# A change to a kernel

A Trainium2 kernel in Tile for eight cores. Each change is traced through the code before it is run; then its result is given, and at the end why.

## The inputs

From the reference program:

~~~python
D_MODEL = 2048
BATCH = 1
SEQ = 256
DEPTH = 2
N_HEADS = 16
HEAD_DIM = D_MODEL // N_HEADS
BRANCH = N_HEADS * HEAD_DIM
PLE_DIM = 256
ROPE_THETA = 10000.0
SB_Q_BLOCK = 128
MOBA_BLOCK = 256
MOBA_TOPK = 3
MOBA_Q_CHUNK = 64
N_A = DEPTH // 2
N_B = DEPTH - N_A
DEEPNORM_ALPHA = (2.0 * DEPTH) ** 0.25
DEEPNORM_BETA = (8.0 * DEPTH) ** -0.25
LN_EPS = 1e-5
NEG_BIG = -1e30
kernel_name = 'yoco_stickbreak_moba_hybrid'
_drawn_inputs = setup_float32
def setup_float32(seed: int = 0) -> dict:
    key = jax.random.key(0)
    ks = jax.random.split(key, 13)
    f32 = jnp.float32
    def nrm(k, shape, scale):
        return jax.random.normal(k, shape, f32) * scale
    return {
        'x': nrm(ks[0], (BATCH, SEQ, D_MODEL), 1.0),
        'p': nrm(ks[1], (DEPTH, BATCH, SEQ, PLE_DIM), 1.0),
        'w_in_a': nrm(ks[2], (N_A, D_MODEL, 4 * BRANCH), D_MODEL ** -0.5),
        'w_out_a': nrm(ks[3], (N_A, BRANCH, D_MODEL), BRANCH ** -0.5 * DEEPNORM_BETA),
        'w_kv': nrm(ks[4], (D_MODEL, 2 * BRANCH), D_MODEL ** -0.5),
        'ln_kv_g': 1.0 + nrm(ks[5], (D_MODEL,), 0.02),
        'ln_kv_b': nrm(ks[6], (D_MODEL,), 0.02),
        'w_in_b': nrm(ks[7], (N_B, D_MODEL, 2 * BRANCH), D_MODEL ** -0.5),
        'w_out_b': nrm(ks[8], (N_B, BRANCH, D_MODEL), BRANCH ** -0.5 * DEEPNORM_BETA),
        'ln_g': 1.0 + nrm(ks[9], (DEPTH, D_MODEL), 0.02),
        'ln_b': nrm(ks[10], (DEPTH, D_MODEL), 0.02),
        'w_ple': nrm(ks[11], (DEPTH, PLE_DIM, D_MODEL), PLE_DIM ** -0.5),
        'w_ple_gate': nrm(ks[12], (DEPTH, D_MODEL, D_MODEL), D_MODEL ** -0.5),
    }
def setup_float32(seed=0):
    import zlib
    import numpy as np
    out = dict(_drawn_inputs(seed))
    spreads = {}
    factors = {'ln_kv_g': 8.0, 'ln_kv_b': 8.0}
    for name, (base, spread) in spreads.items():
        noise = np.random.default_rng([zlib.crc32(name.encode()), seed]).standard_normal(out[name].shape)
        drawn = base * np.exp(spread * noise) if base else spread * noise
        out[name] = jnp.asarray(drawn.astype(out[name].dtype))
    for name, factor in factors.items():
        out[name] = (out[name] * factor).astype(out[name].dtype)
    return out
def setup_inputs():
    return {k: jnp.asarray(v).astype(jnp.bfloat16) for k, v in setup_float32(0).items()}
~~~

## The kernel

This version passes the check below.

~~~python
import math
import ml_dtypes
import numpy as np
from concourse import bass, mybir
BF = mybir.dt.bfloat16
F16 = mybir.dt.float16
F32 = mybir.dt.float32
AF = mybir.ActivationFunctionType
OP = mybir.AluOpType
AX = mybir.AxisListType
ET = mybir.EngineType
D = 2048
S = 256
KT = 16
NP = 4
ALPHA = math.sqrt(2.0)
EPS = 1e-5
SCALE = 1.0 / math.sqrt(128.0)
GROUPS = [list(range(8))]
CORES = ("core_a", "core_b", "hbm")
def input_shard_spec():
    col = (None, None, CORES)
    return {"w_out_a": col, "w_out_b": col, "w_ple_gate": col, "w_ple": col}
def _consts():
    i = np.arange(128)
    ident = np.eye(128, dtype=np.float32)
    past_bias = np.where(i[:, None] < i[None, :], 0.0, -1e30)
    causal_bias = np.where(i[None, :] <= i[:, None], 0.0, -1e30)
    uneg = np.where(i[:, None] >= i[None, :], -1.0, 0.0)
    half = 64
    inv = 10000.0 ** (-np.arange(half, dtype=np.float64) / half)
    ang = np.arange(S, dtype=np.float64)[None, :] * inv[:, None]
    cos = np.concatenate([np.cos(ang), np.cos(ang)], axis=0)
    sin = np.concatenate([np.sin(ang), -np.sin(ang)], axis=0)
    rest = np.concatenate([past_bias, causal_bias], axis=1)
    trig = np.concatenate([uneg, cos, sin], axis=1)
    to = lambda a, t: np.ascontiguousarray(a.astype(t))
    return to(ident, ml_dtypes.bfloat16), to(rest, ml_dtypes.bfloat16), to(trig, np.float16)
def kernel(tc, ins, outs):
    nc = tc.nc
    out = outs[0]
    V, A, P, T, SP = nc.vector, nc.scalar, nc.gpsimd, nc.tensor, nc.sync
    pid_sp = nc.sync.partition_id()
    pid_v = nc.vector.partition_id()
    A.preload_act_table_set("natural_log_exp_and_others")
    c_ident, c_rest, c_trig = _consts()
    d_ident = nc.inline_tensor(c_ident, name="c_ident")
    d_rest = nc.inline_tensor(c_rest, name="c_rest")
    d_trig = nc.inline_tensor(c_trig, name="c_trig")
    with (
        tc.sbuf_pool(name="big", bufs=1) as big,
        tc.sbuf_pool(name="work", bufs=2) as wk,
        tc.psum_pool(name="pmm", bufs=4) as pmm,
        tc.psum_pool(name="patt", bufs=2) as patt,
        tc.psum_pool(name="ptp", bufs=2) as ptp,
    ):
        ident = big.tile([128, 128], BF, name="ident")
        rest = big.tile([128, 256], BF, name="rest")
        trig = big.tile([128, 640], F16, name="trig")
        lnn = big.tile([96, 128], BF, name="lnn")
        xn = [[big.tile([128, 1024], BF, name=f"xn{h}{c}") for c in range(2)] for h in range(2)]
        pn = [big.tile([128, 2, 256], BF, name=f"pn{l}") for l in range(2)]
        A.dma_start(out=ident[:], in_=d_ident[:, :])
        def load_x(h):
            for c in range(2):
                SP.dma_start(
                    out=xn[h][c][:],
                    in_=ins["x"][0, h * 128 : (h + 1) * 128, c * 1024 : (c + 1) * 1024],
                )
        chain = []
        pending = []
        def load_w(name, src, tags=None):
            view = src.rearrange("(kt p) c -> p kt c", p=128)
            n = KT // NP
            tiles = []
            def piece(c):
                nm = f"{name}_{c}"
                t = big.tile([128, n, 256], BF, name=nm, tag=tags[c] if tags else nm)
                tiles.append(t)
                return SP.dma_start(out=t[:], in_=view[:, c * n : (c + 1) * n, :])
            pending.extend((piece, c) for c in range(NP))
            return lambda kt: tiles[kt // n][:, kt % n, :]
        def more(n, dep=None):
            for _ in range(n):
                piece, c = pending.pop(0)
                i = piece(c)
                if dep is not None:
                    after(i, dep)
                    dep = None
                if len(chain) >= 16:
                    after(i, chain[-3])
                chain.append(i)
        def after(inst, dep):
            tc.add_manual_dep(
                inst.ins,
                dep.ins.name,
                mybir.DependencyInfo(mybir.DependencyClass.Sync, mybir.DependencyReason.DATA),
                reason="keep the DMA queue short",
            )
        col = lambda j: bass.ds(pid_sp * 256 + D * j, 256)
        tags = lambda nm: [f"{nm}_{c}" for c in range(NP)]
        wa = {}
        load_x(0)
        wa["k"] = load_w("wak", ins["w_in_a"][0][:, col(1)])
        more(4)
        load_x(1)
        wa["q"] = load_w("waq", ins["w_in_a"][0][:, col(0)])
        wa["z"] = load_w("waz", ins["w_in_a"][0][:, col(3)])
        wa["v"] = load_w("wav", ins["w_in_a"][0][:, col(2)])
        more(12)
        wple = [big.tile([128, 2, 256], BF, name=f"wple{l}") for l in range(2)]
        gbb = big.tile([128, 2, 256], BF, name="gbb")
        small = [
            (rest[:], d_rest[:, :]),
            (trig[:], d_trig[:, :]),
            (lnn[0:32, :], ins["ln_g"].rearrange("l (a b) -> (l a) b", b=128)),
            (lnn[32:64, :], ins["ln_b"].rearrange("l (a b) -> (l a) b", b=128)),
            (lnn[64:80, :], ins["ln_kv_g"].rearrange("(a b) -> a b", b=128)),
            (lnn[80:96, :], ins["ln_kv_b"].rearrange("(a b) -> a b", b=128)),
            (pn[0][:], ins["p"][0, 0].rearrange("(h q) c -> q h c", q=128)),
            (wple[0][:], ins["w_ple"][0].rearrange("(kt p) c -> p kt c", p=128)),
            (pn[1][:], ins["p"][1, 0].rearrange("(h q) c -> q h c", q=128)),
            (wple[1][:], ins["w_ple"][1].rearrange("(kt p) c -> p kt c", p=128)),
        ]
        for n, nm in enumerate(("ln_g", "ln_b")):
            small.append((gbb[:, n, :], ins[nm][1:2, bass.ds(pid_sp * 256, 256)].to_broadcast([128, 256])))
        with tc.manual_schedule(engines={ET.Pool}):
            for n, (o_, i_) in enumerate(small[:8]):
                i = P.dma_start(out=o_, in_=i_)
                after(i, chain[(2, 4, 12, 12, 12, 12, 13, 13)[n]])
        wo = [None, None]
        wg = [None, None]
        wb = {}
        wo[0] = load_w("woa", ins["w_out_a"][0])
        wg[0] = load_w("wga", ins["w_ple_gate"][0])
        wb["q"] = load_w("wbq", ins["w_in_b"][0][:, col(0)])
        wb["z"] = load_w("wbz", ins["w_in_b"][0][:, col(1)], tags("waz"))
        wb["k"] = load_w("wbk", ins["w_kv"][:, col(0)], tags("waq"))
        wb["v"] = load_w("wbv", ins["w_kv"][:, col(1)], tags("wav"))
        wo[1] = load_w("wob", ins["w_out_b"][0], ("xn00", "xn01", "xn10", "xn11"))
        wg[1] = load_w("wgb", ins["w_ple_gate"][1], tags("wak"))
        more(10)
        marks = {}
        past2 = rest[:, 0:128].unsqueeze(1).to_broadcast([128, 2, 128])
        causal = rest[:, 128:256]
        uneg = trig[:, 0:128]
        cosT = trig[:, 128:384]
        sinT = trig[:, 384:640]
        identh_t = big.tile([128, 128], F16, name="identh")
        identh = identh_t[:]
        neg1 = big.tile([128, 128], F16, name="neg1")
        V.memset(neg1[:], -1.0)
        ones_bf = big.tile([128, 1], BF, name="ones_bf")
        V.memset(ones_bf[:], 1.0)
        eps = big.tile([128, 1], F32, name="eps")
        V.memset(eps[:], EPS)
        mean8 = big.tile([8, 128], F32, name="mean8")
        V.memset(mean8[:], 1.0 / D)
        gth = {}
        shared = []
        for nm in ("o0", "u0", "x", "xs", "o1", "u1"):
            for h in range(2):
                t = big.tile([128, 8, 2, 128], F16 if nm[0] == "x" else BF, name=f"g_{nm}{h}")
                gth[nm, h] = t
                shared.append(t[:])
        for nm in ("s0", "sx", "s1"):
            for h in range(2):
                t = big.tile([8, 256], F32, name=f"g_{nm}{h}")
                gth[nm, h] = t
                shared.append(t[:])
        for h in range(2):
            t = big.tile([128, 8, 256], BF, name=f"g_out{h}")
            gth["out", h] = t
            shared.append(t[:])
        with tc.collective(replica_groups=GROUPS, shared_outs=shared, sems=len(gth)) as cc:
            sem_of = {key: cc.sems[n] for n, key in enumerate(gth)}
            def exchange(nm, h, payload, pattern):
                dst = gth[nm, h]
                inc = cc.remote_dma_broadcast_einops(
                    dst[:], payload, remote_sem=sem_of[nm, h], repeat=pattern
                )
                cc.wait_inc(sem_of[nm, h], inc, acquire=[dst[:]])
            FULL = "R p j t -> S p R j t"
            STAT = "R p f -> S (R p) f"
            xT = [big.tile([128, KT, 128], BF, name=f"xT{h}") for h in range(2)]
            xloc = [big.tile([128, 2, 128], BF, name=f"xloc{h}") for h in range(2)]
            zeros = big.tile([128, 512], BF, name="zeros")
            def warm(n):
                ps = pmm.tile([128, 512], F32, name="mm")
                for _ in range(n):
                    T.matmul(ps[:], lhsT=zeros[:, 0:128], rhs=zeros[:], start=True, stop=True)
            def make_xT(h):
                for c in range(4):
                    ps = ptp.tile([128, 4, 128], BF, name="tp")
                    for n in range(4):
                        kt = c * 4 + n
                        T.transpose(ps[:, n, :], xn[h][kt // 8][:, (kt % 8) * 128 : (kt % 8 + 1) * 128], ident[:])
                    dst = xT[h][:, c * 4 : (c + 1) * 4, :]
                    if c % 2 == 0:
                        V.tensor_copy(out=dst, in_=ps[:])
                    else:
                        A.copy(out=dst, in_=ps[:])
                V.tensor_copy(out=xloc[h][:], in_=xT[h][:, bass.ds(pid_v * 2, 2), :])
            def lin_ct(act, w, ps, ct):
                for kt in range(KT):
                    T.matmul(
                        ps[ct][:],
                        lhsT=w(kt)[:, ct * 128 : (ct + 1) * 128],
                        rhs=act(kt),
                        start=kt == 0,
                        stop=kt == KT - 1,
                    )
            def lin_N(act, w, ps, part=None):
                for kt in range(KT) if part is None else range(part * 8, part * 8 + 8):
                    T.matmul(ps, lhsT=act(kt), rhs=w(kt), start=kt == 0, stop=kt == KT - 1)
            def ct_ps():
                return [pmm.tile([128, 128], F32, name="mm") for _ in range(2)]
            def new_ps():
                return pmm.tile([128, 2, 128], F32, name="mm")
            def finite_1p(e):
                V.tensor_scalar(out=e, in0=e, scalar1=1e30, scalar2=1.0, op0=OP.min, op1=OP.add)
            def sig_tail(e):
                finite_1p(e)
                A.activation(out=e, in_=e, func=AF.Ln)
                A.activation(out=e, in_=e, func=AF.Exp, scale=-1.0)
            def silu_T(ps, key):
                e = wk.tile([128, 2, 128], F32, name="sil_e", tag="tmp")
                z = wk.tile([128, 2, 128], F32, name="sz")
                for ct in range(2):
                    A.activation(out=e[:, ct, :], in_=ps[ct][:], func=AF.Exp, scale=-1.0)
                sig_tail(e[:])
                yield
                for ct in range(2):
                    V.tensor_tensor(out=z[:, ct, :], in0=ps[ct][:], in1=e[:, ct, :], op=OP.mult)
                sz[key] = z
                yield
            qT = [big.tile([128, 2, 128], BF, name=f"qT{h}") for h in range(2)]
            kT = [big.tile([128, 2, 128], BF, name=f"kT{h}") for h in range(2)]
            vv = [big.tile([128, 256], BF, name=f"vv{h}") for h in range(2)]
            sz = {}
            xact = lambda h: (lambda kt: xT[h][:, kt, :])
            def proj0_v(h):
                ps = new_ps()
                flat = ps[:].rearrange("p a b -> p (a b)")
                lin_N(xact(h), wa["v"], flat, 0)
                yield
                lin_N(xact(h), wa["v"], flat, 1)
                V.tensor_copy(out=vv[h][:], in_=flat)
                yield
            def proj0(nm, h):
                ps = ct_ps()
                for ct in range(2):
                    lin_ct(xact(h), wa[nm], ps, ct)
                    if nm == "k":
                        V.tensor_copy(out=kT[h][:, ct, :], in_=ps[ct][:])
                    elif nm == "q":
                        A.mul(out=qT[h][:, ct, :], in_=ps[ct][:], mul=SCALE)
                return ps
            def stick(h):
                nkb = h + 1
                zs = patt.tile([128, 2, 2, 128], F32, name="att")
                na = wk.tile([128, 2, 2, 128], F32, name="st_na")
                sp = wk.tile([128, 2, 2, 128], F16, name="st_sp")
                w = wk.tile([128, 2, 2, 128], BF, name="st_w")
                for kb in range(nkb):
                    for hd in range(2):
                        T.matmul(
                            zs[:, kb, hd, :],
                            lhsT=kT[kb][:, hd, :],
                            rhs=qT[h][:, hd, :],
                            start=kb == 0 and hd == 0,
                            stop=False,
                            skip_group_check=True,
                        )
                    if kb == h:
                        T.matmul(zs[:, kb], lhsT=ident[:], rhs=past2, start=False, stop=True, skip_group_check=True)
                yield
                zz = [zs[:, 0:nkb, hd, :] for hd in range(2)]
                nn = [na[:, 0:nkb, hd, :] for hd in range(2)]
                for hd in range(2):
                    V.tensor_scalar(out=nn[hd], in0=zz[hd], scalar1=60.0, scalar2=None, op0=OP.min)
                for hd in range(2):
                    A.activation(out=nn[hd], in_=nn[hd], func=AF.Exp)
                    A.activation(out=nn[hd], in_=nn[hd], func=AF.Ln, bias=1.0)
                    V.tensor_tensor(out=sp[:, 0:nkb, hd, :], in0=zz[hd], in1=nn[hd], op=OP.max)
                yield
                for hd in range(2):
                    for kb in range(nkb):
                        for jb in range(kb, nkb):
                            T.matmul(
                                zs[:, kb, hd, :],
                                lhsT=uneg if jb == kb else neg1[:],
                                rhs=sp[:, jb, hd, :],
                                start=False,
                                stop=jb == nkb - 1,
                                skip_group_check=True,
                            )
                for hd in range(2):
                    A.activation(out=w[:, 0:nkb, hd, :], in_=zz[hd], func=AF.Exp)
                yield
                o = attend(h, lambda kb: vv[kb], lambda kb, hd: w[:, kb, hd, :])
                yield
                gate_send("o0", h, o, sz[0, h])
                yield
            def attend(h, v_of, w_of):
                o = ptp.tile([128, 2, 128], F32, name="tp")
                for hd in range(2):
                    for kb in range(h + 1):
                        T.matmul(
                            o[:, hd, :],
                            lhsT=v_of(kb)[:, hd * 128 : (hd + 1) * 128],
                            rhs=w_of(kb, hd),
                            start=kb == 0,
                            stop=kb == h,
                        )
                return o
            def gate_send(nm, h, o, z):
                og = wk.tile([128, 2, 128], BF, name="og")
                V.tensor_tensor(out=og[:], in0=o[:], in1=z[:], op=OP.mult)
                exchange(nm, h, og[:], FULL)
            lnT = big.tile([128, 6, KT], F32, name="lnT")
            lnTb = big.tile([128, 6, KT], BF, name="lnTb")
            lnl = big.tile([128, 6, 2], F32, name="lnl")
            lng_a = big.tile([128, 2, 2], F32, name="lng_a")
            G0, G1, B0, B1, GK, BK = range(6)
            def ln_prep():
                ps = ptp.tile([128, 96], BF, name="tp")
                T.transpose(ps[:], lnn[:], ident[0:96, 0:96])
                V.tensor_copy(out=lnT[:].rearrange("p a b -> p (a b)"), in_=ps[:])
                V.tensor_copy(out=lnTb[:].rearrange("p a b -> p (a b)"), in_=ps[:])
                V.tensor_copy(out=lnl[:], in_=lnT[:, :, bass.ds(pid_v * 2, 2)])
                V.tensor_scalar(out=lng_a[:], in0=lnl[:, 0:2, :], scalar1=ALPHA, scalar2=None, op0=OP.mult)
            ple0 = [big.tile([128, 2, 128], F32, name=f"ple0_{h}") for h in range(2)]
            ple1 = [big.tile([128, 256], F32, name=f"ple1_{h}") for h in range(2)]
            pT = [big.tile([128, 2, S], BF, name=f"pT{l}") for l in range(2)]
            def ple_T(l):
                ps = ptp.tile([128, 2, 2, 128], BF, name="tp")
                for h in range(2):
                    for c in range(2):
                        T.transpose(ps[:, c, h, :], pn[l][:, h, c * 128 : (c + 1) * 128], ident[:])
                V.tensor_copy(out=pT[l][:].rearrange("p a b -> p (a b)"), in_=ps[:].rearrange("p a b c -> p (a b c)"))
            def ple_prep(l):
                for h in range(2):
                    ps = new_ps()
                    tok = slice(h * 128, (h + 1) * 128)
                    flat = ps[:].rearrange("p a b -> p (a b)")
                    if l == 1:
                        for kt in range(2):
                            T.matmul(
                                flat, lhsT=pT[1][:, kt, tok], rhs=wple[1][:, kt, :], start=kt == 0, stop=kt == 1
                            )
                        A.copy(out=ple1[h][:], in_=flat)
                        continue
                    for ct in range(2):
                        for kt in range(2):
                            T.matmul(
                                ps[:, ct, :],
                                lhsT=wple[0][:, kt, ct * 128 : (ct + 1) * 128],
                                rhs=pT[0][:, kt, tok],
                                start=kt == 0,
                                stop=kt == 1,
                            )
                    A.copy(out=ple0[h][:], in_=ps[:])
            def resid(nm, l, h, res):
                gres = wk.tile([128, 2, 128], F32, name="gres")
                for ct in range(2):
                    V.tensor_scalar(
                        out=gres[:, ct, :], in0=res[:, ct, :], scalar1=lng_a[:, l, ct : ct + 1], scalar2=None, op0=OP.mult
                    )
                ps = ct_ps()
                src = gth[nm, h]
                act = lambda kt: src[:, kt // 2, kt % 2, :]
                u = wk.tile([128, 2, 128], F32, name="u")
                ub = wk.tile([128, 2, 2, 128], BF, name="ub")
                uu[l, h] = u
                ug = wk.tile([128, 2, 128], BF, name="ug")
                for ct in range(2):
                    lin_ct(act, wo[l], ps, ct)
                    marks["u", l, h, ct] = V.scalar_tensor_tensor(
                        out=ug[:, ct, :],
                        in0=ps[ct][:],
                        scalar=lnl[:, G0 + l, ct : ct + 1],
                        in1=gres[:, ct, :],
                        op0=OP.mult,
                        op1=OP.add,
                    )
                    if ct == 0:
                        yield
                exchange(f"u{l}", h, ug[:], FULL)
                for ct in range(2):
                    V.scalar_tensor_tensor(
                        out=ub[:, ct, 0, :], in0=res[:, ct, :], scalar=ALPHA, in1=ps[ct][:], op0=OP.mult, op1=OP.add
                    )
                    A.activation(out=ub[:, ct, 1, :], in_=ub[:, ct, 0, :], func=AF.Square)
                for ct in range(2):
                    if l == 1:
                        V.scalar_tensor_tensor(
                            out=u[:, ct, :],
                            in0=ps[ct][:],
                            scalar=lnl[:, G1, ct : ct + 1],
                            in1=gres[:, ct, :],
                            op0=OP.mult,
                            op1=OP.add,
                        )
                        continue
                    V.scalar_tensor_tensor(
                        out=u[:, ct, :], in0=res[:, ct, :], scalar=ALPHA, in1=ps[ct][:], op0=OP.mult, op1=OP.add
                    )
                yield
                yield from send_stats(f"s{l}", h, ub)
            def send_stats(nm, h, ub):
                ps = ptp.tile([1, 256], F32, name="tp")
                for ct in range(2):
                    T.matmul(
                        ps[:],
                        lhsT=ones_bf[:],
                        rhs=ub[:, ct].rearrange("p a b -> p (a b)"),
                        start=ct == 0,
                        stop=ct == 1,
                    )
                st = wk.tile([1, 256], F32, name="st")
                marks[nm, h] = A.copy(out=st[:], in_=ps[:])
                exchange(nm, h, st[:], STAT)
                yield
            def stats_bc(nm, h):
                ps = ptp.tile([128, 2, 128], F32, name="tp")
                T.matmul(ps[:].rearrange("p a b -> p (a b)"), lhsT=mean8[:], rhs=gth[nm, h][:], start=True, stop=True)
                mr = wk.tile([128, 2, 128], F32, name="mr")
                sq = wk.tile([128, 128], F32, name="msq")
                A.activation(out=sq[:], in_=ps[:, 0, :], func=AF.Square)
                V.tensor_copy(out=mr[:, 0, :], in_=ps[:, 0, :])
                V.tensor_tensor(out=sq[:], in0=ps[:, 1, :], in1=sq[:], op=OP.subtract)
                A.activation(out=sq[:], in_=sq[:], func=AF.Ln, bias=eps[:])
                A.activation(out=mr[:, 1, :], in_=sq[:], func=AF.Exp, scale=-0.5)
                return mr
            def normed(src, mr, gi, bi, name, dt):
                t = wk.tile([128, 2, 128], F32, name="nrm")
                mu = mr[:, 0:1, :].to_broadcast([128, 2, 128])
                rs = mr[:, 1:2, :].to_broadcast([128, 2, 128])
                V.tensor_tensor(out=t[:], in0=src[:], in1=mu, op=OP.subtract)
                V.tensor_tensor(out=t[:], in0=t[:], in1=rs, op=OP.mult)
                o = wk.tile([128, 2, 128], dt, name=name)
                for ct in range(2):
                    A.activation(
                        out=o[:, ct, :],
                        in_=t[:, ct, :],
                        func=AF.Identity,
                        scale=lnl[:, gi, ct : ct + 1],
                        bias=lnl[:, bi, ct : ct + 1],
                    )
                return o
            cd0 = big.tile([128, 2, 2], F32, name="cd0")
            def first_gate_sums():
                ps = ptp.tile([128, 2, 2], F32, name="tp")
                for ct in range(2):
                    for kt in range(KT):
                        T.matmul(
                            ps[:, ct, :],
                            lhsT=wg[0](kt)[:, ct * 128 : (ct + 1) * 128],
                            rhs=lnTb[:, G0 : B1 : 2, kt],
                            start=kt == 0,
                            stop=kt == KT - 1,
                        )
                V.tensor_scalar(out=cd0[:], in0=ps[:], scalar1=-1.0, scalar2=None, op0=OP.mult)
            x2 = [None, None]
            uu = {}
            class Gate0:
                def __init__(self, h):
                    self.h = h
                    self.ps = ct_ps()
                def ct(self, ct):
                    src = gth["u0", self.h]
                    lin_ct(lambda kt: src[:, kt // 2, kt % 2, :], wg[0], self.ps, ct)
                def stats(self):
                    self.mr = stats_bc("s0", self.h)
                    self.nr = wk.tile([128, 2, 128], F32, name="nrm")
                    mu = self.mr[:, 0:1, :].to_broadcast([128, 2, 128])
                    V.tensor_tensor(out=self.nr[:], in0=uu[0, self.h][:], in1=mu, op=OP.subtract)
                def epi(self):
                    self.epi1()
                    self.epi2()
                def epi1(self):
                    h, ps, mr, nr = self.h, self.ps, self.mr, self.nr
                    t = wk.tile([128, 2, 128], F32, name="ga_t", tag="tmp")
                    xb = wk.tile([128, 2, 128], F16, name="x2b")
                    x1 = wk.tile([128, 2, 128], F32, name="x1")
                    cts = [t[:, ct, :] for ct in range(2)]
                    rs = mr[:, 1:2, :].to_broadcast([128, 2, 128])
                    for ct in range(2):
                        V.scalar_tensor_tensor(
                            out=cts[ct], in0=mr[:, 0, :], scalar=cd0[:, ct, 0:1], in1=ps[ct][:], op0=OP.mult, op1=OP.add
                        )
                    for ct in range(2):
                        V.tensor_tensor(out=cts[ct], in0=cts[ct], in1=mr[:, 1, :], op=OP.mult)
                        A.activation(out=cts[ct], in_=cts[ct], func=AF.Exp, scale=-1.0, bias=cd0[:, ct, 1:2])
                    V.tensor_tensor(out=nr[:], in0=nr[:], in1=rs, op=OP.mult)
                    for tt in cts:
                        finite_1p(tt)
                        A.activation(out=tt, in_=tt, func=AF.Ln)
                    self.rest = (h, nr, t, xb, x1, cts)
                def epi2(self):
                    h, nr, t, xb, x1, cts = self.rest
                    for ct in range(2):
                        V.tensor_scalar(
                            out=x1[:, ct, :],
                            in0=nr[:, ct, :],
                            scalar1=lnl[:, G0, ct : ct + 1],
                            scalar2=lnl[:, B0, ct : ct + 1],
                            op0=OP.mult,
                            op1=OP.add,
                        )
                    for tt in cts:
                        A.activation(out=tt, in_=tt, func=AF.Exp, scale=-1.0)
                    for ct in range(2):
                        V.tensor_tensor(out=cts[ct], in0=cts[ct], in1=ple0[h][:, ct, :], op=OP.mult)
                    for ct in range(2):
                        V.tensor_tensor(out=xb[:, ct, :], in0=cts[ct], in1=x1[:, ct, :], op=OP.add)
                    exchange("x", h, xb[:], FULL)
                    ub = wk.tile([128, 2, 2, 128], BF, name="ub")
                    self.sx = send_stats("sx", h, ub)
                    V.tensor_copy(out=ub[:, :, 0, :], in_=xb[:])
                    A.activation(out=ub[:, :, 1, :], in_=xb[:], func=AF.Square)
                    xf = wk.tile([128, 2, 128], F32, name="x2f")
                    V.tensor_tensor(out=xf[:], in0=t[:], in1=x1[:], op=OP.add)
                    x2[h] = xf
            xs_mr = {}
            def xs_stats(h):
                xs_mr[h] = stats_bc("sx", h)
            def xs_send(h):
                xs = normed(x2[h], xs_mr[h], GK, BK, "xsb", F16)
                exchange("xs", h, xs[:], FULL)
            k1 = [big.tile([128, 2, 128], F16, name=f"k1{h}") for h in range(2)]
            q1 = [big.tile([128, 2, 128], F16, name=f"q1{h}") for h in range(2)]
            v1 = [big.tile([128, 256], F16, name=f"v1{h}") for h in range(2)]
            def rope(ps, h, dst, scale):
                raw = wk.tile([128, 2, 128], F16, name="rp_raw")
                for ct in range(2):
                    A.mul(out=raw[:, ct, :], in_=ps[ct][:], mul=scale)
                tok = slice(h * 128, (h + 1) * 128)
                cs = cosT[:, tok].unsqueeze(1)
                m1 = wk.tile([128, 2, 128], F16, name="rp_m1")
                m2 = wk.tile([128, 2, 128], F16, name="rp_m2")
                V.tensor_tensor(out=m1[:], in0=raw[:], in1=cs.to_broadcast([128, 2, 128]), op=OP.mult)
                for a, b in ((0, 64), (64, 0)):
                    V.tensor_tensor(
                        out=m2[b : b + 64],
                        in0=raw[a : a + 64],
                        in1=sinT[a : a + 64, tok].unsqueeze(1).to_broadcast([64, 2, 128]),
                        op=OP.mult,
                    )
                V.tensor_tensor(out=dst, in0=m1[:], in1=m2[:], op=OP.add)
            def proj1(nm, h):
                src = gth["x" if nm in "qz" else "xs", h]
                act = lambda kt: src[:, kt // 2, kt % 2, :]
                if nm == "v":
                    ps = new_ps()
                    flat = ps[:].rearrange("p a b -> p (a b)")
                    lin_N(act, wb["v"], flat)
                    A.copy(out=v1[h][:], in_=flat)
                    yield
                    return
                ps = ct_ps()
                lin_ct(act, wb[nm], ps, 0)
                yield
                lin_ct(act, wb[nm], ps, 1)
                if nm == "z":
                    zg = silu_T(ps, (1, h))
                    next(zg)
                    next(zg)
                else:
                    rope(ps, h, (q1 if nm == "q" else k1)[h][:], SCALE if nm == "q" else 1.0)
                yield
            def attn1(h):
                nk = (h + 1) * 128
                sc = []
                for hd in range(2):
                    t = patt.tile([128, 256], F32, name="att")
                    sc.append(t)
                    for kb in range(h + 1):
                        T.matmul(
                            t[:, kb * 128 : (kb + 1) * 128],
                            lhsT=q1[h][:, hd, :],
                            rhs=k1[kb][:, hd, :],
                            start=kb == 0,
                            stop=False,
                            skip_group_check=True,
                        )
                    T.matmul(
                        t[:, h * 128 : nk], lhsT=ident[:], rhs=causal, start=False, stop=True, skip_group_check=True
                    )
                pe = [wk.tile([128, 256], F16, name=f"pe{hd}") for hd in range(2)]
                pb = [wk.tile([128, 256], F16, name=f"pb{hd}") for hd in range(2)]
                m = [wk.tile([128, 1], F32, name=f"mx{hd}") for hd in range(2)]
                zs = [wk.tile([128, 1], F32, name=f"zs{hd}") for hd in range(2)]
                pt = [wk.tile([128, 2, 128], F16, name=f"pt{hd}") for hd in range(2)]
                for hd in range(2):
                    V.tensor_reduce(out=m[hd][:], in_=sc[hd][:, 0:nk], axis=AX.X, op=OP.max, negate=True)
                    A.activation(
                        out=pe[hd][:, 0:nk], in_=sc[hd][:, 0:nk], func=AF.Exp, bias=m[hd][:], accum_out=zs[hd][:]
                    )
                for hd in range(2):
                    V.reciprocal(out=zs[hd][:], in_=zs[hd][:])
                    V.tensor_scalar(
                        out=pb[hd][:, 0:nk], in0=pe[hd][:, 0:nk], scalar1=zs[hd][:], scalar2=None, op0=OP.mult
                    )
                yield
                for hd in range(2):
                    tp = ptp.tile([128, 2, 128], F16, name="tp")
                    for kb in range(h + 1):
                        T.transpose(tp[:, kb, :], pb[hd][:, kb * 128 : (kb + 1) * 128], identh)
                    if hd == 0:
                        V.tensor_copy(out=pt[hd][:, 0 : h + 1, :], in_=tp[:, 0 : h + 1, :])
                    else:
                        A.copy(out=pt[hd][:, 0 : h + 1, :], in_=tp[:, 0 : h + 1, :])
                yield
                o = attend(h, lambda kb: v1[kb], lambda kb, hd: pt[hd][:, kb, :])
                gate_send("o1", h, o, sz[1, h])
                yield
            cdb = big.tile([128, 2, 256], F32, name="cdb")
            identf = big.tile([128, 128], F32, name="identf")
            def second_gate_sums():
                ps = ptp.tile([128, 2, 2], F32, name="tp")
                for ct in range(2):
                    for kt in range(KT):
                        T.matmul(
                            ps[:, ct, :],
                            lhsT=wg[1](kt)[:, ct * 128 : (ct + 1) * 128],
                            rhs=lnTb[:, G1 : B1 + 1 : 2, kt],
                            start=kt == 0,
                            stop=kt == KT - 1,
                        )
                hi = big.tile([128, 2, 2], BF, name="cd_hi")
                lo = big.tile([128, 2, 2], BF, name="cd_lo")
                V.tensor_copy(out=hi[:], in_=ps[:])
                V.tensor_tensor(out=lo[:], in0=ps[:], in1=hi[:], op=OP.subtract)
                yield
                ps = ptp.tile([128, 2, 256], F32, name="tp")
                for n in range(2):
                    for ct in range(2):
                        for part in (hi, lo):
                            T.matmul(
                                ps[:, n, ct * 128 : (ct + 1) * 128],
                                lhsT=part[:, ct, n : n + 1].to_broadcast([128, 128]),
                                rhs=ident[:],
                                start=n == 0 and ct == 0 and part is hi,
                                stop=part is lo,
                                skip_group_check=True,
                            )
                A.copy(out=cdb[:], in_=ps[:])
                yield
            class Last:
                def __init__(self, h):
                    self.h = h
                    src = gth["u1", h]
                    self.act = lambda kt: src[:, kt // 2, kt % 2, :]
                def turn(self):
                    u = uu[1, self.h]
                    self.uT = patt.tile([128, 256], F32, name="att")
                    for ct in range(2):
                        T.transpose(self.uT[:, ct * 128 : (ct + 1) * 128], u[:, ct, :], identf[:])
                def stats(self):
                    st = gth["s1", self.h]
                    cols = ptp.tile([128, 2], F32, name="tp")
                    for n in range(2):
                        T.matmul(
                            cols[:, n : n + 1],
                            lhsT=st[:, n * 128 : (n + 1) * 128],
                            rhs=mean8[:, 0:1],
                            start=True,
                            stop=True,
                        )
                    nmu, var, rstd, nrstd, std, nmr = (wk.tile([128, 1], F32, name=f"mv{n}") for n in range(6))
                    self.m2 = wk.tile([128, 256], F32, name="fm2", tag="x1")
                    self.x1 = wk.tile([128, 256], F32, name="fx1", tag="nrm")
                    self.nrstd = nrstd
                    A.activation(out=var[:], in_=cols[:, 0:1], func=AF.Square)
                    V.tensor_scalar(out=nmu[:], in0=cols[:, 0:1], scalar1=-1.0, scalar2=None, op0=OP.mult)
                    V.tensor_tensor(out=var[:], in0=cols[:, 1:2], in1=var[:], op=OP.subtract)
                    A.activation(out=var[:], in_=var[:], func=AF.Ln, bias=eps[:])
                    A.activation(out=rstd[:], in_=var[:], func=AF.Exp, scale=-0.5)
                    A.activation(out=std[:], in_=var[:], func=AF.Exp, scale=0.5)
                    V.tensor_scalar(out=self.m2[:], in0=cdb[:, 0, :], scalar1=nmu[:], scalar2=None, op0=OP.mult)
                    V.tensor_tensor(out=nmr[:], in0=nmu[:], in1=rstd[:], op=OP.mult)
                    V.tensor_scalar(out=nrstd[:], in0=rstd[:], scalar1=-1.0, scalar2=None, op0=OP.mult)
                    V.scalar_tensor_tensor(
                        out=self.m2[:], in0=cdb[:, 1, :], scalar=std[:], in1=self.m2[:], op0=OP.mult, op1=OP.add
                    )
                    V.scalar_tensor_tensor(
                        out=self.x1[:], in0=gbb[:, 0, :], scalar=nmr[:], in1=gbb[:, 1, :], op0=OP.mult, op1=OP.add
                    )
                    V.scalar_tensor_tensor(
                        out=self.x1[:], in0=self.uT[:], scalar=rstd[:], in1=self.x1[:], op0=OP.mult, op1=OP.add
                    )
                def gate(self, part):
                    if part == 0:
                        self.ps = new_ps()
                        self.flat = self.ps[:].rearrange("p a b -> p (a b)")
                    lin_N(self.act, wg[1], self.flat, part)
                def epi1(self):
                    t = wk.tile([128, 256], F32, name="ft", tag="tmp")
                    self.t = [t[:, c * 128 : (c + 1) * 128] for c in range(2)]
                    for c in range(2):
                        cs = slice(c * 128, (c + 1) * 128)
                        V.tensor_tensor(out=self.t[c], in0=self.flat[:, cs], in1=self.m2[:, cs], op=OP.add)
                        A.activation(out=self.t[c], in_=self.t[c], func=AF.Exp, scale=self.nrstd[:])
                    for t in self.t:
                        finite_1p(t)
                        A.activation(out=t, in_=t, func=AF.Ln)
                def epi2(self):
                    h = self.h
                    ob = wk.tile([128, 256], BF, name="ob")
                    for t in self.t:
                        A.activation(out=t, in_=t, func=AF.Exp, scale=-1.0)
                    for c in range(2):
                        cs = slice(c * 128, (c + 1) * 128)
                        V.tensor_tensor(out=self.t[c], in0=self.t[c], in1=ple1[h][:, cs], op=OP.mult)
                    for c in range(2):
                        cs = slice(c * 128, (c + 1) * 128)
                        V.tensor_tensor(out=ob[:, cs], in0=self.t[c], in1=self.x1[:, cs], op=OP.add)
                    exchange("out", h, ob[:], "R p f -> S p R f")
                    SP.dma_start(
                        out=out[0, h * 128 : (h + 1) * 128, :].rearrange("p (r c) -> p r c", r=8),
                        in_=gth["out", h][:],
                    )
            with tc.manual_schedule(engines={ET.Pool, ET.SP, ET.PE, ET.DVE, ET.Activation}):
                V.memset(zeros[:], 0.0)
                warm(4)
                make_xT(0)
                proj0("k", 0)
                make_xT(1)
                V.tensor_copy(out=identf[:], in_=ident[:])
                V.tensor_copy(out=identh, in_=ident[:])
                proj0("k", 1)
                proj0("q", 0)
                sa, sb = stick(0), stick(1)
                proj0("q", 1)
                next(sa)
                next(sa)
                z = silu_T(proj0("z", 0), (0, 0))
                next(sa)
                next(z)
                next(z)
                v = proj0_v(0)
                next(v)
                next(v)
                next(sb)
                next(sa)
                next(sa)
                next(sb)
                ln_prep()
                z = silu_T(proj0("z", 1), (0, 1))
                v = proj0_v(1)
                next(v)
                next(sb)
                next(z)
                ple_T(0)
                next(v)
                next(z)
                next(sb)
                next(sb)
                ra, rb = resid("o0", 0, 0, xloc[0]), resid("o0", 0, 1, xloc[1])
                next(ra)
                next(ra)
                more(5, marks["u", 0, 0, 0])
                first_gate_sums()
                next(ra)
                ple_prep(0)
                next(rb)
                next(rb)
                more(4, marks["u", 0, 1, 0])
                for o_, i_ in small[8:10]:
                    SP.dma_start(out=o_, in_=i_)
                more(1)
                ga, gb = Gate0(0), Gate0(1)
                ga.ct(0)
                next(rb)
                ga.stats()
                ga.ct(1)
                ga.epi()
                gb.ct(0)
                gb.ct(1)
                next(ga.sx)
                gb.stats()
                more(3, marks["sx", 0])
                gb.epi1()
                ple_T(1)
                ple_prep(1)
                warm(2)
                qa, za, ka, va = (proj1(nm, 0) for nm in "qzkv")
                qb, zb, kb, vb = (proj1(nm, 1) for nm in "qzkv")
                next(qa)
                xs_stats(0)
                gb.epi2()
                xs_send(0)
                next(qa)
                next(za)
                next(gb.sx)
                more(len(pending), marks["sx", 1])
                for o_, i_ in small[10:]:
                    after(SP.dma_start(out=o_, in_=i_), chain[-1])
                next(za)
                next(qb)
                next(qb)
                xs_stats(1)
                xs_send(1)
                next(ka)
                next(ka)
                next(va)
                aa, ab = attn1(0), attn1(1)
                next(aa)
                next(kb)
                next(aa)
                next(kb)
                next(aa)
                next(zb)
                next(ab)
                next(zb)
                next(vb)
                ra, rb = resid("o1", 1, 0, x2[0]), resid("o1", 1, 1, x2[1])
                next(ab)
                next(ra)
                next(ab)
                next(ra)
                la, lb = Last(0), Last(1)
                sg = second_gate_sums()
                next(sg)
                next(ra)
                next(sg)
                la.turn()
                next(rb)
                next(rb)
                la.stats()
                la.gate(0)
                next(rb)
                la.gate(1)
                la.epi1()
                lb.turn()
                lb.stats()
                la.epi2()
                lb.gate(0)
                lb.gate(1)
                lb.epi1()
                lb.epi2()
~~~

## The check

Each version is built for the chip and then run in the instruction-level simulator with its race detector on. The run must end, and the outputs must be finite and agree with the reference within bounds. A version can fail by a data race, a semaphore race, a deadlock, NaN or inf, wrong values, a read of memory that it has not written, or a refusal by the build. The simulator fills memory that was never written with NaN and refuses most reads of bytes that still belong to an earlier tile. Tile gives a tile its slot at its first write; tiles of one tag take their slots in the order in which the code first writes them, while other ready work may be reordered; a deadlock over slots is found when the kernel is built.

## Change 1, to the kernel above

~~~diff
--- before.py
+++ after.py
@@ -125,9 +125,9 @@
         for n, nm in enumerate(("ln_g", "ln_b")):
             small.append((gbb[:, n, :], ins[nm][1:2, bass.ds(pid_sp * 256, 256)].to_broadcast([128, 256])))
         with tc.manual_schedule(engines={ET.Pool}):
-            for n, (o_, i_) in enumerate(small[:8]):
+            for n, (o_, i_) in enumerate(small[:10]):
                 i = P.dma_start(out=o_, in_=i_)
-                after(i, chain[(2, 4, 12, 12, 12, 12, 13, 13)[n]])
+                after(i, chain[(2, 4, 12, 12, 12, 12, 13, 13, 15, 15)[n]])
         wo = [None, None]
         wg = [None, None]
         wb = {}
@@ -341,7 +341,7 @@
                 V.tensor_copy(out=pT[l][:].rearrange("p a b -> p (a b)"), in_=ps[:].rearrange("p a b c -> p (a b c)"))
             def ple_prep(l):
                 for h in range(2):
-                    ps = new_ps()
+                    ps = patt.tile([128, 2, 128], F32, name="att")
                     tok = slice(h * 128, (h + 1) * 128)
                     flat = ps[:].rearrange("p a b -> p (a b)")
                     if l == 1:
@@ -475,7 +475,7 @@
                     self.mr = stats_bc("s0", self.h)
                     self.nr = wk.tile([128, 2, 128], F32, name="nrm")
                     mu = self.mr[:, 0:1, :].to_broadcast([128, 2, 128])
-                    V.tensor_tensor(out=self.nr[:], in0=uu[0, self.h][:], in1=mu, op=OP.subtract)
+                    P.tensor_tensor(out=self.nr[:], in0=uu[0, self.h][:], in1=mu, op=OP.subtract)
                 def epi(self):
                     self.epi1()
                     self.epi2()
@@ -493,15 +493,9 @@
                     for ct in range(2):
                         V.tensor_tensor(out=cts[ct], in0=cts[ct], in1=mr[:, 1, :], op=OP.mult)
                         A.activation(out=cts[ct], in_=cts[ct], func=AF.Exp, scale=-1.0, bias=cd0[:, ct, 1:2])
-                    V.tensor_tensor(out=nr[:], in0=nr[:], in1=rs, op=OP.mult)
-                    for tt in cts:
-                        finite_1p(tt)
-                        A.activation(out=tt, in_=tt, func=AF.Ln)
-                    self.rest = (h, nr, t, xb, x1, cts)
-                def epi2(self):
-                    h, nr, t, xb, x1, cts = self.rest
+                    P.tensor_tensor(out=nr[:], in0=nr[:], in1=rs, op=OP.mult)
                     for ct in range(2):
-                        V.tensor_scalar(
+                        P.tensor_scalar(
                             out=x1[:, ct, :],
                             in0=nr[:, ct, :],
                             scalar1=lnl[:, G0, ct : ct + 1],
@@ -509,6 +503,12 @@
                             op0=OP.mult,
                             op1=OP.add,
                         )
+                    for tt in cts:
+                        finite_1p(tt)
+                        A.activation(out=tt, in_=tt, func=AF.Ln)
+                    self.rest = (h, nr, t, xb, x1, cts)
+                def epi2(self):
+                    h, nr, t, xb, x1, cts = self.rest
                     for tt in cts:
                         A.activation(out=tt, in_=tt, func=AF.Exp, scale=-1.0)
                     for ct in range(2):
@@ -685,10 +685,10 @@
                     V.scalar_tensor_tensor(
                         out=self.m2[:], in0=cdb[:, 1, :], scalar=std[:], in1=self.m2[:], op0=OP.mult, op1=OP.add
                     )
-                    V.scalar_tensor_tensor(
+                    P.scalar_tensor_tensor(
                         out=self.x1[:], in0=gbb[:, 0, :], scalar=nmr[:], in1=gbb[:, 1, :], op0=OP.mult, op1=OP.add
                     )
-                    V.scalar_tensor_tensor(
+                    P.scalar_tensor_tensor(
                         out=self.x1[:], in0=self.uT[:], scalar=rstd[:], in1=self.x1[:], op0=OP.mult, op1=OP.add
                     )
                 def gate(self, part):
@@ -754,8 +754,10 @@
                 next(sb)
                 next(z)
                 ple_T(0)
+                ple_T(1)
                 next(v)
                 next(z)
+                ple_prep(1)
                 next(sb)
                 next(sb)
                 ra, rb = resid("o0", 0, 0, xloc[0]), resid("o0", 0, 1, xloc[1])
@@ -768,41 +770,37 @@
                 next(rb)
                 next(rb)
                 more(4, marks["u", 0, 1, 0])
-                for o_, i_ in small[8:10]:
-                    SP.dma_start(out=o_, in_=i_)
                 more(1)
                 ga, gb = Gate0(0), Gate0(1)
                 ga.ct(0)
                 next(rb)
                 ga.stats()
                 ga.ct(1)
-                ga.epi()
                 gb.ct(0)
+                ga.epi1()
+                gb.stats()
+                ga.epi2()
                 gb.ct(1)
                 next(ga.sx)
-                gb.stats()
                 more(3, marks["sx", 0])
                 gb.epi1()
-                ple_T(1)
-                ple_prep(1)
-                warm(2)
+                gb.epi2()
                 qa, za, ka, va = (proj1(nm, 0) for nm in "qzkv")
                 qb, zb, kb, vb = (proj1(nm, 1) for nm in "qzkv")
                 next(qa)
+                next(gb.sx)
                 xs_stats(0)
-                gb.epi2()
                 xs_send(0)
-                next(qa)
-                next(za)
-                next(gb.sx)
                 more(len(pending), marks["sx", 1])
                 for o_, i_ in small[10:]:
                     after(SP.dma_start(out=o_, in_=i_), chain[-1])
+                next(qa)
+                next(za)
+                xs_stats(1)
+                xs_send(1)
                 next(za)
                 next(qb)
                 next(qb)
-                xs_stats(1)
-                xs_send(1)
                 next(ka)
                 next(ka)
                 next(va)
@@ -810,8 +808,8 @@
                 next(aa)
                 next(kb)
                 next(aa)
+                next(aa)
                 next(kb)
-                next(aa)
                 next(zb)
                 next(ab)
                 next(zb)
~~~

### Trace

1. The hunks in order.
 - Pool DMA loop: `small[:8]` becomes `small[:10]`; `pn[1]` and `wple[1]` load from Pool after `chain[15]`.
 - `ple_prep`: its PSUM tile moves from pool `pmm` tag `mm` to pool `patt` tag `att`, 1 KiB per partition.
 - `Gate0.stats`: the `nr` subtract moves from V to P.
 - `epi1`: the `nr` multiply and the `x1` `tensor_scalar` move to P, the latter out of `epi2`.
 - `Last.stats`: two `scalar_tensor_tensor` into `self.x1` move to P.
 - Main order: `ple_T(1)` and `ple_prep(1)` move early; SP loads of `small[8:10]` go; `ga`/`gb`, `xs`, `aa`/`kb` steps are reordered; `warm(2)` goes.

2. Pool DMA hunk. Is `chain[15]` defined? `more(4)` and `more(12)` precede the loop, so `chain` has 16 entries, 0 to 15. The tuple has ten values for n = 0..9. `small` holds ten entries before the two `gbb` appends, twelve in all, so `[:10]` is rest, trig, four lnn, pn0, wple0, pn1, wple1, and `small[10:]` is still the two `gbb` rows. Each destination is written exactly once. Closed.

3. `ple_prep` in `patt`. The pool has 2 buffers; tag `att` is also used by `stick` (`zs`), `attn1` and `Last.turn`. PSUM totals stay 4 + 2 + 2 = 8 banks. The first new use is `ple_prep(1)`, between `next(z)` and `next(sb)`. Which `att` tiles are live there? `stick(0)`'s `zs` was first written at the first `next(sa)`, and `sa` takes five steps: two, one, then two before `sb`'s second. Its last reader is the Exp of step 3. `stick(1)`'s `zs` takes slot 2 at the first `next(sb)`. Steps of `sb` so far: `next(sb)`, `next(sb)`, then `next(sb)` after `proj0_v(1)`'s first half. That third step issues the final Exp reads of `zs`. So `ple_prep(1)` tile h=0 takes `sa`'s slot and h=1 takes `sb`'s slot, both with every accessor already issued. `next(sb)` four and five use `ptp` and the SBUF `w`. No cycle. `A.copy` into `ple1[h]` drains each tile.

4. Does `ple_prep(1)` find its operands written? `pT[1]` comes from `ple_T(1)`, just before; it transposes `pn[1]`, loaded by Pool. The Pool DMA waits on `chain[15]`, an SP load issued before any compute. `more(10)` adds loads whose `after` uses `chain[-3]`, independent of PE. No wait on PE closes a loop. `ple_prep(0)` later uses `att` while no other `att` tile is live. `ptp` for `ple_T(1)`: `ple_T(0)`'s tile is copied by V at once; `stats`, `attend` tiles come in order. Between `ple_T(1)` and `next(sb)` no `ptp` tile waits on a later instruction. Closed.

5. `Gate0.stats` on P. Operands: `self.nr` (SBUF F32), `uu[0,h]` (SBUF `wk`), `mr` (SBUF `wk`, broadcast). No PSUM operand. Legal. `epi1`: `nr`, `rs` SBUF; `x1`, `lnl` columns SBUF. Legal as well. Tile inserts the cross-engine semaphores V to P and P to V.

6. `wk` slots, bufs 2, under the new order `ga.stats, ga.ct(1), gb.ct(0), ga.epi1, gb.stats, ga.epi2, gb.ct(1), next(ga.sx), gb.epi1, gb.epi2`. Tag `nrm`: ga.nr, gb.nr, then `normed`'s t in `xs_send(0)`: ga.nr's last reader is P's `x1`, issued in `ga.epi1`. Tag `tmp`: ga_t, gb_t; prior were `sil_e`. ga_t's last read is `xf` in `ga.epi2`; gb_t takes the other slot. Tag `mr`: ga, gb, then `xs_stats(0)`: ga's last reader is in `epi1`. Tag `ub`: `resid` uses two; ga.epi2's `ub` takes ra's, whose statistics matmul ran at ra's third `next`; gb.epi2's takes rb's, whose statistics ran at rb's third, before `ga.stats`. Both closed. But `send_stats("sx", h, ub)` is a generator: `next(ga.sx)` runs after `ub` is filled; `next(gb.sx)` runs after `gb.epi2`. Closed. `x2f`: two tiles, both kept until `resid` layer 1. `x1`: two, then `fm2` by tag, released by then.

7. `ct_ps` tiles in `pmm`, 4 slots: `Gate0.__init__` only names tiles; slots come at first write. ga.ct(0), ga.ct(1), gb.ct(0), gb.ct(1) take four. Before them rb's two tiles must be read: `ga.ct(0)` is before `next(rb)`, whose third step only sends statistics; rb's second step issued all V reads of `ps`. Then `qa`'s first step needs ga's tile, read by V in `ga.epi1`, before it. Though `gb.ct(0)` now precedes `ga.epi1`, no slot beyond four is needed. Closed.

8. xs order: `next(qa)` takes one `mm`, `next(gb.sx)`, then `xs_stats(0)` reads `gth["sx",0]`, sent by `next(ga.sx)`. `xs_stats(1)` after `next(gb.sx)`. `marks["sx",1]` is set before `more(len(pending), ...)`. `next(ka)` reads `xs` 0, sent earlier. In attention, `next(aa)` three reads `v1[0]`, written by `next(va)`, and `sz[1,0]` from `next(za)`. `next(kb)` two completes `k1[1]` before `next(ab)`. Closed.

9. `Last.stats` on P. First op: `gbb` and `nmr` in SBUF, `x1` SBUF. Legal. Second op reads `in0=self.uT[:]`. Where is `uT`? `turn` says `self.uT = patt.tile([128, 256], F32, name="att")`, and `patt` is `tc.psum_pool(name="patt", bufs=2)`. So a GpSimd instruction takes a PSUM operand. The Trainium skill's PSUM page says GpSimd cannot touch PSUM and that such an op fails the compiler back end's verifier. Could the engine be reassigned? The call is `P.scalar_tensor_tensor` with `P = nc.gpsimd`, explicit, not an any-engine op. No SBUF copy of `uT` is made. The operand stays illegal for both `la` and `lb`.

10. Weighing. The reorderings, slot reuse and early layer-1 projection close. The PSUM read from GpSimd is certain on every schedule and is met at build, before any run. The forecast is that the build refuses the kernel at the `P.scalar_tensor_tensor` whose `in0` is `self.uT`.

Verdict before the run: the build refuses it (chance of passing: 3 in 100).

### Result

The version was refused by the build.

~~~text
ValueError: I-1625: Engine Pool is invalid for TensorScalarPtr instruction. Must be DVE. A scalar_tensor_tensor runs only on the Vector engine (DVE), and the compiler refuses the program. Use nc.vector.scalar_tensor_tensor
~~~

## Trying a fix

The message says that a scalar_tensor_tensor, built as TensorScalarPtr, runs only on DVE and that Pool is invalid for it. Change 1 turned two such calls in `Last.stats` from `V` into `P`, and they are the only `P.scalar_tensor_tensor` calls. Both are refused by opcode alone, so step 9 was wrong to call the first legal because its operands are in SBUF. The message names no PSUM operand, but the second call has the further fault found in step 9: `self.uT` comes from `patt`. A repair that keeps both calls as scalar_tensor_tensor has to give them an engine that has the operation and, for the second, access to PSUM; `V` supplies both. The `tensor_tensor` and `tensor_scalar` calls moved to `P` in `Gate0` read SBUF only and are another kind of call, so they stay.

~~~diff
--- before.py
+++ after.py
@@ -686,8 +686,8 @@
                         out=self.m2[:], in0=cdb[:, 1, :], scalar=std[:], in1=self.m2[:], op0=OP.mult, op1=OP.add
                     )
-                    P.scalar_tensor_tensor(
+                    V.scalar_tensor_tensor(
                         out=self.x1[:], in0=gbb[:, 0, :], scalar=nmr[:], in1=gbb[:, 1, :], op0=OP.mult, op1=OP.add
                     )
-                    P.scalar_tensor_tensor(
+                    V.scalar_tensor_tensor(
                         out=self.x1[:], in0=self.uT[:], scalar=rstd[:], in1=self.x1[:], op0=OP.mult, op1=OP.add
                     )
~~~

No scalar_tensor_tensor is left on Pool, and `self.uT` is read from PSUM by the Vector engine. Both calls are as in the passing kernel, so they bring no new space or slot need. The rest of the change now meets the build and the run for the first time: four `mm` slots and two `att` slots suffice on a recount, and each exchange precedes its reader. The remaining risk is a refusal of the Pool `tensor_scalar` with two pointer scalars. A pass is likely. Chance of passing: 86 in 100.

The patched version passed the check.

The pass bears out that the build's refusal lay in these two calls, though it does not show at which of them the build stopped, and that the remaining hunks hold together under the check; no hunk was tested alone, and the patched version was not run on a chip. The patch cures the fault and adds no order beyond the passing kernel's in these lines. It gives up the move of both `self.x1` calls to GpSimd and keeps the rest of the change.

## Why change 1 failed

The rule that decides the case comes from the build's own message and concerns the operation, not where its operands lie: a scalar_tensor_tensor has to be issued on the Vector engine. Before the change both `self.x1` calls were `V` calls, which met that rule and also allowed the read of `self.uT` from a `patt` tile. `P` is `nc.gpsimd`, an explicit choice, so the build had no freedom to pick another engine.

On a chip. The build refuses this version, so no program exists and nothing reaches a chip.

The trace in hindsight. The forecast of a refusal by the build was right, but by a different rule from the one reported. Step 9 decided it on the PSUM operand `self.uT`; the message refuses the operation itself on Pool.

Step 9 is false where it says of the first call "Legal". Step 10 pins the refusal to the call "whose `in0` is `self.uT`"; the message names no line, and the `gbb` call, written first, is the likely one.

The PSUM read is a second fault by the skill page, its own refusal not run; the patched version does not have it. That version keeps the remaining hunks, so its pass supports the closures in steps 2 to 8, including the `P.tensor_scalar` and `P.tensor_tensor` calls of `Gate0`.

To carry over. When a call is moved from the Vector engine to GpSimd, check first that GpSimd has that operation (`scalar_tensor_tensor` is refused there), and then that no operand lies in PSUM.
